# A change to a kernel

A Trainium2 kernel in Tile. Each change is traced through the code before it is run; then its result is given, and at the end why.

## The reference

~~~python
import math
import jax, jax.numpy as jnp
from jax import lax
import numpy as np
D_MODEL = 2048
BATCH = 1
SEQ = 256
DEPTH = 1
N_MEM = 256
BRANCH_W = 1024
N_BRANCH = 3
CHUNK = 128
SG_GROUPS = 8
SG_GROUP_W = BRANCH_W // SG_GROUPS
SSM_GROUP_W = 16
SSM_GROUPS = BRANCH_W // SSM_GROUP_W
SSM_STATE = 64
XA_HEADS = 4
XA_HEAD_DIM = BRANCH_W // XA_HEADS
N_IN = 7 * BRANCH_W + N_BRANCH * D_MODEL
EPS = 1e-6
DT_MIN = 1e-3
DT_MAX = 1e-1
EIG_CLIP = 1e-4
kernel_name = 'hybrid_sg_s5_memxattn_trunk'
def rms_norm(x, g):
    xf = x.astype(jnp.float32)
    y = xf * lax.rsqrt(jnp.mean(xf * xf, axis=-1, keepdims=True) + EPS)
    return (y * g.astype(jnp.float32)).astype(x.dtype)
def layer_norm(x, g, b):
    xf = x.astype(jnp.float32)
    mu = jnp.mean(xf, axis=-1, keepdims=True)
    xc = xf - mu
    y = xc * lax.rsqrt(jnp.mean(xc * xc, axis=-1, keepdims=True) + EPS)
    return (y * g.astype(jnp.float32) + b.astype(jnp.float32)).astype(x.dtype)
def spatial_gating(u, v, ln_g, ln_b, w_s, b_s):
    bsz, seq, _ = v.shape
    n_chunks = seq // CHUNK
    vn = layer_norm(v, ln_g, ln_b).reshape(bsz, n_chunks, CHUNK, SG_GROUPS, SG_GROUP_W)
    causal = jnp.tril(jnp.ones((CHUNK, CHUNK), dtype=bool))
    w = jnp.where(causal[None], w_s, 0).astype(vn.dtype)
    z = jnp.einsum('gts,bcsgd->bctgd', w, vn) + b_s.T[None, None, :, :, None].astype(vn.dtype)
    return u * z.reshape(bsz, seq, BRANCH_W)
def s5_branch(u, a_re, a_im, log_dt, b_re, b_im, c_re, c_im, d, glu_w, glu_b):
    bsz, seq, _ = u.shape
    f32 = jnp.float32
    uf = u.astype(f32).reshape(bsz, seq, SSM_GROUPS, SSM_GROUP_W)
    lam = lax.complex(jnp.minimum(a_re.astype(f32), -EIG_CLIP), a_im.astype(f32))
    dt = jnp.exp(log_dt.astype(f32))[:, None]
    lam_bar = jnp.exp(lam * dt)
    b_mat = lax.complex(b_re.astype(f32), b_im.astype(f32))
    b_bar = ((lam_bar - 1) / lam)[:, :, None] * b_mat
    c_mat = lax.complex(c_re.astype(f32), c_im.astype(f32))
    bu = jnp.einsum('bsgh,gph->bsgp', uf.astype(jnp.complex64), b_bar)
    a_el = jnp.broadcast_to(lam_bar, bu.shape)
    def combine(left, right):
        a_l, s_l = left
        a_r, s_r = right
        return a_r * a_l, a_r * s_l + s_r
    _, states = lax.associative_scan(combine, (a_el, bu), axis=1)
    y = jnp.einsum('bsgp,ghp->bsgh', states, c_mat).real + d.astype(f32) * uf
    y = jax.nn.gelu(y.reshape(bsz, seq, BRANCH_W)).astype(u.dtype)
    return y * jax.nn.sigmoid(y @ glu_w + glu_b)
def memory_cross_attention(q, mem_n, w_k, w_v):
    bsz, seq, _ = q.shape
    n_mem = mem_n.shape[1]
    qh = q.reshape(bsz, seq, XA_HEADS, XA_HEAD_DIM)
    k = (mem_n @ w_k).reshape(bsz, n_mem, XA_HEADS, XA_HEAD_DIM)
    v = (mem_n @ w_v).reshape(bsz, n_mem, XA_HEADS, XA_HEAD_DIM)
    scores = jnp.einsum('bshd,bmhd->bhsm', qh, k).astype(jnp.float32) * (XA_HEAD_DIM ** -0.5)
    p = jax.nn.softmax(scores, axis=-1).astype(v.dtype)
    o = jnp.einsum('bhsm,bmhd->bshd', p, v)
    return o.reshape(bsz, seq, BRANCH_W)
def hybrid_layer(x, mem, pre_g, post_g, mem_g, w_in, sg_ln_g, sg_ln_b, sg_w, sg_b,
                 a_re, a_im, log_dt, b_re, b_im, c_re, c_im, d, glu_w, glu_b,
                 xa_wk, xa_wv, w_branch, w_out):
    bsz, seq, _ = x.shape
    h = rms_norm(x, pre_g)
    proj = h @ w_in
    splits = [BRANCH_W * i for i in range(1, 8)]
    a_u, a_v, a_g, b_x, b_g, x_q, x_g, gate_logits = jnp.split(proj, splits, axis=-1)
    y_a = spatial_gating(a_u, a_v, sg_ln_g, sg_ln_b, sg_w, sg_b) * jax.nn.silu(a_g)
    y_b = s5_branch(b_x, a_re, a_im, log_dt, b_re, b_im, c_re, c_im, d, glu_w, glu_b) * jax.nn.silu(b_g)
    y_x = memory_cross_attention(x_q, rms_norm(mem, mem_g), xa_wk, xa_wv) * jax.nn.silu(x_g)
    ys = jnp.stack([y_a, y_b, y_x], axis=2)
    branch = jnp.einsum('bsnc,ncd->bsnd', ys, w_branch)
    gates = jax.nn.sigmoid(gate_logits.reshape(bsz, seq, N_BRANCH, D_MODEL))
    merged = jnp.sum(gates * branch, axis=2)
    out = merged @ w_out
    return x + rms_norm(out, post_g)
def setup_inputs(seed: int = 0) -> dict:
    key = jax.random.key(seed)
    ks = jax.random.split(key, 26)
    f32 = jnp.float32
    def nrm(k, shape, scale):
        return jax.random.normal(k, shape, f32) * scale
    L, D, W = DEPTH, D_MODEL, BRANCH_W
    G, H, P = SSM_GROUPS, SSM_GROUP_W, SSM_STATE
    x = nrm(ks[0], (BATCH, SEQ, D), 1.0)
    mem = nrm(ks[1], (BATCH, N_MEM, D), 1.0)
    pre_norm_g = 1.0 + nrm(ks[2], (L, D), 0.05)
    post_norm_g = 1.0 + nrm(ks[3], (L, D), 0.05)
    mem_norm_g = 1.0 + nrm(ks[4], (L, D), 0.05)
    w_in = nrm(ks[5], (L, D, N_IN), D ** -0.5)
    sg_ln_g = 1.0 + nrm(ks[6], (L, W), 0.05)
    sg_ln_b = nrm(ks[7], (L, W), 0.01)
    sg_w = nrm(ks[8], (L, SG_GROUPS, CHUNK, CHUNK), 0.5 * CHUNK ** -0.5)
    sg_b = 1.0 + nrm(ks[9], (L, SG_GROUPS, CHUNK), 0.1)
    ssm_a_re = -0.5 + nrm(ks[10], (L, G, P), 0.01)
    ssm_a_im = jnp.broadcast_to(math.pi * jnp.arange(P, dtype=f32), (L, G, P))
    ssm_log_dt = jax.random.uniform(ks[11], (L, G), f32, math.log(DT_MIN), math.log(DT_MAX))
    ssm_b_re = nrm(ks[12], (L, G, P, H), (2 * H) ** -0.5)
    ssm_b_im = nrm(ks[13], (L, G, P, H), (2 * H) ** -0.5)
    ssm_c_re = nrm(ks[14], (L, G, H, P), P ** -0.5)
    ssm_c_im = nrm(ks[15], (L, G, H, P), P ** -0.5)
    ssm_d = nrm(ks[16], (L, G, H), 0.5)
    glu_w = nrm(ks[17], (L, W, W), W ** -0.5)
    glu_b = nrm(ks[18], (L, W), 0.01)
    xa_wk = nrm(ks[19], (L, D, W), D ** -0.5)
    xa_wv = nrm(ks[20], (L, D, W), D ** -0.5)
    w_branch = nrm(ks[21], (L, N_BRANCH, W, D), W ** -0.5)
    w_out = nrm(ks[22], (L, D, D), D ** -0.5)
    return {'x': x, 'mem': mem, 'pre_norm_g': pre_norm_g, 'post_norm_g': post_norm_g,
            'mem_norm_g': mem_norm_g, 'w_in': w_in, 'sg_ln_g': sg_ln_g, 'sg_ln_b': sg_ln_b,
            'sg_w': sg_w, 'sg_b': sg_b, 'ssm_a_re': ssm_a_re, 'ssm_a_im': ssm_a_im,
            'ssm_log_dt': ssm_log_dt, 'ssm_b_re': ssm_b_re, 'ssm_b_im': ssm_b_im,
            'ssm_c_re': ssm_c_re, 'ssm_c_im': ssm_c_im, 'ssm_d': ssm_d, 'glu_w': glu_w,
            'glu_b': glu_b, 'xa_wk': xa_wk, 'xa_wv': xa_wv, 'w_branch': w_branch, 'w_out': w_out}
def reference(x, mem, pre_norm_g, post_norm_g, mem_norm_g, w_in, sg_ln_g, sg_ln_b, sg_w, sg_b,
              ssm_a_re, ssm_a_im, ssm_log_dt, ssm_b_re, ssm_b_im, ssm_c_re, ssm_c_im, ssm_d,
              glu_w, glu_b, xa_wk, xa_wv, w_branch, w_out):
    for l in range(DEPTH):
        x = hybrid_layer(x, mem, pre_norm_g[l], post_norm_g[l], mem_norm_g[l], w_in[l],
                         sg_ln_g[l], sg_ln_b[l], sg_w[l], sg_b[l],
                         ssm_a_re[l], ssm_a_im[l], ssm_log_dt[l], ssm_b_re[l], ssm_b_im[l],
                         ssm_c_re[l], ssm_c_im[l], ssm_d[l], glu_w[l], glu_b[l],
                         xa_wk[l], xa_wv[l], w_branch[l], w_out[l])
    return x
_drawn_inputs = setup_inputs
def setup_inputs(seed=0):
    import zlib
    import numpy as np
    out = dict(_drawn_inputs(seed))
    spreads = {}
    factors = {'mem_norm_g': 8.0,
     'sg_ln_g': 29.974,
     'sg_ln_b': 200.0,
     'ssm_a_re': 64.0,
     'ssm_a_im': 30.184,
     'ssm_log_dt': 30.504,
     'ssm_b_re': 41.464,
     'ssm_b_im': 41.36,
     'ssm_c_re': 41.208,
     'ssm_c_im': 41.704,
     'glu_w': 26.779,
     'glu_b': 200.0,
     'sg_b': 5.263,
     'ssm_d': 3.41}
    for name, (base, spread) in spreads.items():
        noise = np.random.default_rng([zlib.crc32(name.encode()), seed]).standard_normal(out[name].shape)
        drawn = base * np.exp(spread * noise) if base else spread * noise
        out[name] = __import__('jax').numpy.asarray(drawn.astype(out[name].dtype))
    for name, factor in factors.items():
        out[name] = (out[name] * factor).astype(out[name].dtype)
    return out
~~~

## The kernel

This version passes the check below. Parts that the changes do not touch are left out, as marked.

~~~python
import math
from contextlib import ExitStack
import concourse.bass as bass
import concourse.tile as tile
from concourse import mybir
from concourse.masks import make_identity
from concourse._compat import with_exitstack
F32 = mybir.dt.float32
F32R = mybir.dt.float32r
I32 = mybir.dt.int32
AF = mybir.ActivationFunctionType
ALU = mybir.AluOpType
AX = mybir.AxisListType
PSUM = bass.MemoryType.PSUM
P = 128
D = 2048
T = 256
W = 1024
NQ = 32
EPS = 1e-6
EIG_CLIP = 1e-4
LOG2E = 1.4426950408889634
LN2_HI = 0.693359375
LN2_LO = -2.12194440054690583e-4
INV2PI = 1.0 / (2.0 * math.pi)
PI2_1 = 6.28125
PI2_2 = 0.0019340515136718750
PI2_3 = 2.0 * math.pi - PI2_1 - PI2_2
RND = 12582912.0
AHEAD = 250
BEHIND = 0
RT = (0.5,0.8,0.3,0.7,0.1,0.6,1.35)
GELU_S = 2.0 * math.sqrt(2.0 / math.pi)
GELU_C = 0.044715
@with_exitstack
def trunk(ctx: ExitStack, tc: tile.TileContext, I, out):
    nc = tc.nc
    v, a, g, pe = nc.vector, nc.scalar, nc.gpsimd, nc.tensor
    const = ctx.enter_context(tc.tile_pool(name="const", bufs=1))
    big = ctx.enter_context(tc.tile_pool(name="big", bufs=1))
    rawp = ctx.enter_context(tc.tile_pool(name="rawp", bufs=3))
    hip = ctx.enter_context(tc.tile_pool(name="hip", bufs=3))
    wk = ctx.enter_context(tc.tile_pool(name="wk", bufs=2))
    s5p = ctx.enter_context(tc.tile_pool(name="s5p", bufs=2))
    s5c = ctx.enter_context(tc.tile_pool(name="s5c", bufs=1))
    accp = ctx.enter_context(tc.tile_pool(name="accp", bufs=2, space=PSUM))
    bup = ctx.enter_context(tc.tile_pool(name="bup", bufs=2, space=PSUM))
    yp = ctx.enter_context(tc.tile_pool(name="yp", bufs=1, space=PSUM))
    miscp = ctx.enter_context(tc.tile_pool(name="miscp", bufs=1, space=PSUM))
    n_ = [0]
    def nm(s):
        n_[0] += 1
        return f"{s}_{n_[0]}"
    def slot(tag, shape, dt=F32):
        return big.tile(shape, dt, tag=tag, name=nm(tag))
    def small(shape, dt=F32):
        s = nm("sm")
        return const.tile(shape, dt, tag=s, name=s)
    def load(src):
        t = rawp.tile([P, 2048], F32, tag="raw", name=nm("raw"))
        nc.sync.dma_start(out=t, in_=src)
        return t
    def split(src):
        hi = hip.tile([P, 1024], F32R, tag="hi", name=nm("hi"))
        lo = hip.tile([P, 1024], F32R, tag="lo", name=nm("lo"))
        with tc.high_priority(offset=AHEAD):
            split_to(hi, lo, src)
        return hi, lo
    def split_to(hi, lo, src):
        a.copy(out=hi, in_=src)
        v.tensor_tensor(out=lo, in0=src, in1=hi.bitcast(F32), op=ALU.subtract)
    def rsqrt(src, n):
        y = small([P, n])
        t = small([P, n])
        h = small([P, n])
        v.tensor_scalar(out=y.bitcast(I32), in0=src.bitcast(I32), scalar1=1, scalar2=None,
                        op0=ALU.arith_shift_right)
        v.tensor_scalar(out=y.bitcast(I32), in0=y.bitcast(I32), scalar1=-1.0, scalar2=float(0x5F3759DF),
                        op0=ALU.mult, op1=ALU.add)
        v.tensor_scalar(out=h, in0=src, scalar1=-0.5, scalar2=None, op0=ALU.mult)
        for _ in range(3):
            v.tensor_tensor(out=t, in0=y, in1=y, op=ALU.mult)
# ... lines 83 to 85 left out
    def acc_tile():
        return accp.tile([P, 2, 512], F32, tag="acc", name=nm("acc"))
    warm = const.tile([P, 1], F32, name="warm")
    g.memset(warm, 0.0)
    a.activation(out=warm, in_=warm, func=AF.Sigmoid)
    vecs = const.tile([P, 16 + 16 + 8 + 8], F32, name="vecs")
    nc.scalar.dma_start(out=vecs, in_=I["vecs"])
    g_pre, g_mem, d_s5, glu_b = vecs[:, 0:16], vecs[:, 16:32], vecs[:, 32:40], vecs[:, 40:48]
    def norm_split(src, gv, dst, k0):
        for k in range(len(dst)):
            kk = k0 + k
            r = src[:, k * T:(k + 1) * T]
            a.activation(out=dst[k][:, 0], in_=r, func=AF.Copy, scale=gv[:, kk:kk + 1])
            v.scalar_tensor_tensor(out=dst[k][:, 1], in0=r, scalar=gv[:, kk:kk + 1],
                                   in1=dst[k][:, 0].bitcast(F32), op0=ALU.mult, op1=ALU.subtract)
    def cm_mm(ps, wh, wl, hl, first, last):
        if not first:
            pe.matmul(ps[:, 0:T], lhsT=wl, rhs=hl[:, 0], start=False, stop=False)
        pe.matmul(ps, lhsT=wh, rhs=hl.rearrange("p h t -> p (h t)"), start=first, stop=last)
        if first:
            pe.matmul(ps[:, 0:T], lhsT=wl, rhs=hl[:, 0], start=False, stop=False)
    def tm_mm(ps, wh, wl, hl, ts_, first, last):
        pe.matmul(ps, lhsT=hl[:, 0, ts_], rhs=wh, start=first, stop=False)
        pe.matmul(ps, lhsT=hl[:, 0, ts_], rhs=wl, start=False, stop=False)
        pe.matmul(ps, lhsT=hl[:, 1, ts_], rhs=wh, start=False, stop=last)
    bg = [iter(()), 0.0, []]
    def bg_next(_):
        n = 0
        while True:
            c = next(bg[0], None)
            if c is None:
                print("left", n)
                return n
            n += 1
    def pump(credit):
        with tc.high_priority(offset=-BEHIND):
            pump_(credit)
    def pump_(credit):
        bg[1] += credit
        for gen in list(bg[2]):
            while True:
                c = next(gen, "end")
                if c == "end":
                    bg[2].remove(gen)
                    break
                if c is None:
                    break
                bg[1] -= c
        while bg[1] > 0:
            c = next(bg[0], None)
            if c is None:
                bg[1] = 0.0
                return
            bg[1] -= c
    rate = {"cm": 0.62, "tm": RT[6]}
    def cm_block(ps, raw, hl):
        for hf in range(2):
            wh, wl = split(raw[:, hf * 1024:(hf + 1) * 1024])
            for k in range(8):
                kk = hf * 8 + k
                cm_mm(ps, wh[:, k * P:(k + 1) * P], wl[:, k * P:(k + 1) * P], hl[kk], kk == 0, kk == 15)
            pump(rate["cm"])
    def tm_quarter(acc, raw, hl, kq, nk):
        for hf in range(2):
            wh, wl = split(raw[:, hf * 1024:(hf + 1) * 1024])
            for k in range(2):
                kk = kq * 4 + hf * 2 + k
                sl = slice(k * 512, (k + 1) * 512)
                for tb in range(2):
                    tm_mm(acc[tb], wh[:, sl], wl[:, sl], hl[kk], slice(tb * P, (tb + 1) * P), kk == 0, kk == nk - 1)
            pump(rate["tm"])
    def fold(ps, bc):
        t = wk.tile([P, 2, T], F32, tag="w0", name=nm("f"))
        a.copy(out=t, in_=ps[:, :, T:2 * T])
        v.tensor_tensor(out=t, in0=ps[:, :, 0:T], in1=t, op=ALU.add)
        return t
    def cm_pairs(src, nblk, hl, evac):
        for bp in range(nblk // 2):
            ps = acc_tile()
            for b in range(2):
                cm_block(ps[:, b], load(src[2 * bp + b]), hl)
            evac(bp, ps)
    xhl = [const.tile([P, 2, T], F32R, name=f"x{k}") for k in range(16)]
    u = slot("U", [P, 8, T])
    acc0 = [acc_tile(), acc_tile()]
    for pc in range(8):
        raw = rawp.tile([P, 2, 768], F32, tag="raw", name=nm("st"), padded_shape=[P, 2, 1024])
        wh = hip.tile([P, 2, 512], F32R, tag="hi", name=nm("hi"))
        wl = hip.tile([P, 2, 512], F32R, tag="lo", name=nm("lo"))
        parts = [slice(0, 1), slice(1, 2)] if pc == 0 else [slice(0, 2)]
        for q in parts:
            nc.sync.dma_start(out=raw[:, q], in_=I["start"][pc][:, q])
        for q in parts:
            for k in range(q.start, q.stop):
                norm_split(raw[:, k, 0:T], g_pre, xhl[2 * pc + k:2 * pc + k + 1], 2 * pc + k)
            split_to(wh[:, q], wl[:, q], raw[:, q, T:768])
            for k in range(q.start, q.stop):
                for b in range(4):
                    ws = slice(b * P, (b + 1) * P)
                    kk = 2 * pc + k
                    cm_mm(acc0[b // 2][:, b % 2], wh[:, k, ws], wl[:, k, ws], xhl[kk], kk == 0, kk == 15)
    ident = const.tile([P, P], F32, name="ident")
    make_identity(nc, ident)
    sp = const.tile([P, 3, NQ], F32, name="sp")
    Cin = [s5p.tile([P, NQ, 16], F32, tag="E", name=nm("Cin")) for _ in range(2)]
    def rms_sq(src):
        ss = small([P, 2])
        r = load(src)
        for hf in range(2):
            rr = r[:, hf * 1024:(hf + 1) * 1024]
            a.activation(out=rr, in_=rr, func=AF.Square, accum_out=ss[:, hf:hf + 1])
        return ss
    nrm = {}
    def rms_row(key, sss, targets):
        ss = small([P, 2])
        for tb in range(2):
            v.tensor_tensor(out=ss[:, tb:tb + 1], in0=sss[tb][:, 0:1], in1=sss[tb][:, 1:2], op=ALU.add)
        ms = small([P, 2])
        v.tensor_scalar(out=ms, in0=ss, scalar1=1.0 / D, scalar2=EPS, op0=ALU.mult, op1=ALU.add)
        yield 0.3
        yield None
        rstd = rsqrt(ms, 2)
        yield 0.8
        yield None
        ones = wk.tile([P, P], F32, tag="w1", name=nm("ones"), padded_shape=[P, 512])
        g.memset(ones, 1.0)
        dg = wk.tile([P, T], F32, tag="w1", name=nm("dg"), padded_shape=[P, 512])
        for tb in range(2):
# ... lines 214 to 217 left out
        ps = miscp.tile([P, 512], F32, tag="misc", name=nm("bc"))
        for tb in range(2):
            ts_ = slice(tb * P, (tb + 1) * P)
            pe.matmul(ps[:, ts_], lhsT=ones, rhs=dg[:, ts_], start=True, stop=True)
        bc = const.tile([P, 1, T], F32, name=f"bc_{key}")
        yield None
# ... lines 224 to 226 left out
        for t, m in targets:
            for i in range(4):
# ... lines 229 to 231 left out
                yield None
            nrm[m] = True
    def mul_to(dst, t, bc):
        v.tensor_tensor(out=dst, in0=t, in1=bc, op=ALU.mult)
    mh = [slot(f"H{i}", [P, 4, 2, T], F32R) for i in range(4)]
    mhl = [mh[k // 4][:, k % 4] for k in range(16)]
    def mem_half(hf):
        r = load(I["memT"][:, hf])
        with tc.high_priority(offset=AHEAD):
            norm_split(r, g_mem, mhl[hf * 8:hf * 8 + 8], hf * 8)
    def fold_u(d, ps):
        a.copy(out=d, in_=ps[..., T:2 * T])
        v.tensor_tensor(out=d, in0=ps[..., 0:T], in1=d, op=ALU.add)
    b45 = [bup.tile([P, 512], F32, tag="bu", name=f"bx{i}") for i in (4, 5)]
# ... lines 246 to 249 left out
    ps = acc_tile()
# ... lines 251 to 258 left out
    cbt = s5c.tile([P, NQ, 2, 32], F32, tag="cb", name="cb")
    g.memset(cbt, 0.0)
    NB = 16
    base = s5c.tile([P, NQ, 2, NB], F32, name="ebase")
    s5r = const.tile([P, NQ], F32, name="s5r")
    pwr = const.tile([P, 8, 2, NQ], F32, name="pwr")
    def tsc(o, i, s1, s2, o0, o1=ALU.bypass):
        v.tensor_scalar(out=o, in0=i, scalar1=s1, scalar2=s2, op0=o0, op1=o1)
    def tt(o, i0, i1, op):
        v.tensor_tensor(out=o, in0=i0, in1=i1, op=op)
    def stt(o, i0, s, i1, o0, o1):
        v.scalar_tensor_tensor(out=o, in0=i0, scalar=s, in1=i1, op0=o0, op1=o1)
    def s5_tables():
        cnt = [0]
        tS = [s5p.tile([P, 16, NQ], F32, tag="s", name=nm("tS"), bufs=4) for _ in range(3)]
        def st():
            cnt[0] += 1
            return tS[(cnt[0] - 1) // 16][:, (cnt[0] - 1) % 16, :]
# ... lines 277 to 335 left out
        cs = st()
# ... lines 337 to 362 left out
        t4 = [s5p.tile([P, NQ, 16], F32, tag="P1", name=nm("t4")) for _ in range(2)]
        q1 = [s5p.tile([P, NQ, NB], F32, tag="P2", name=nm("q1")) for _ in range(2)]
# ... lines 365 to 382 left out
        for lv in range(8):
            m = 1 << lv
            if m < NB:
                cr = pwr[:, lv, 0].unsqueeze(2).broadcast_to([P, NQ, m])
                ci = pwr[:, lv, 1].unsqueeze(2).broadcast_to([P, NQ, m])
                A, B = q1[0][:, :, 0:m], q1[1][:, :, 0:m]
# ... lines 389 to 404 left out
    def s5_load(q):
        rw = s5p.tile([P, 2, P], F32, tag="rw", name=nm("sb"))
        g.dma_start(out=rw, in_=I["s5b"][q])
        return rw
    def s5_prep(q, rw, hl):
        j = q % 4
        B4 = s5p.tile([P, 2, P], F32R, tag="B4", name=nm("B4"))
        U4 = s5p.tile([P, T], F32R, tag="U4", name=nm("U4"))
        if j == 0:
            hl = s5p.tile([P, 2, T], F32R, tag="uhl", name=nm("uhl"), bufs=1)
# ... lines 415 to 423 left out
    def e_start(q):
        E = s5p.tile([P, 2, T], F32, tag="E", name=nm("E"))
        a.copy(out=E[:, :, 0:NB], in_=base[:, q])
        return E
    def e_level(E, q, lv):
        m = 1 << lv
        cr, ci = pwr[:, lv, 0, q:q + 1], pwr[:, lv, 1, q:q + 1]
        t = wk.tile([P, 2, m], F32, tag="w2", name=nm("t"), padded_shape=[P, 2, P])
        a.activation(out=t, in_=E[:, :, 0:m], func=AF.Copy, scale=ci)
        stt(E[:, 0, m:2 * m], E[:, 0, 0:m], cr, t[:, 1, :], ALU.mult, ALU.subtract)
        stt(E[:, 1, m:2 * m], E[:, 1, 0:m], cr, t[:, 0, :], ALU.mult, ALU.add)
        return 0.13 + 2 * m * 0.00104
    def bu_mm(B4, U4):
        bu = bup.tile([P, 2, T], F32, tag="bu", name=nm("bu"))
        for ri in range(2):
            pe.matmul(bu[:, ri, :], lhsT=B4[:, ri, :], rhs=U4, start=True, stop=True)
        return bu
    def s5_main():
        yield from s5_tables()
        while "u" not in nrm:
            yield None
        B4, U4, hl = yield from s5_prep(0, s5_load(0), None)
        rw = s5_load(1)
        E = e_start(0)
        for lv in range(4, 8):
            yield e_level(E, 0, lv)
        bu = bu_mm(B4, U4)
        B4, U4, hl = yield from s5_prep(1, rw, hl)
        rw = s5_load(2)
        ss = []
        pend = None
        for q in range(NQ):
            nE = e_start(q + 1) if q + 1 < NQ else None
            Er = E[:, 0:1, :].broadcast_to([P, 2, T])
            Ei = E[:, 1:2, :].broadcast_to([P, 2, T])
            p1 = s5p.tile([P, 2, T], F32, tag="P1", name=nm("p1"))
            p2 = s5p.tile([P, 2, T], F32, tag="P2", name=nm("p2"))
            if nE is not None:
                yield e_level(nE, q + 1, 4)
            tt(p1, bu, Er, ALU.mult)
            tt(p2, bu, Ei, ALU.mult)
            yield 1.2
            if nE is not None:
                yield e_level(nE, q + 1, 5)
            tt(p1[:, 0], p1[:, 0], p2[:, 1], ALU.add)
            tt(p1[:, 1], p1[:, 1], p2[:, 0], ALU.subtract)
            yield 0.7
            nbu = bu_mm(B4, U4) if q + 1 < NQ else None
            if q + 2 < NQ:
                B4, U4, hl = yield from s5_prep(q + 2, rw, hl)
# ... lines 474 to 478 left out
            yield 1.2
            if pend is not None:
                yield from s5_gelu(*pend)
                pend = None
            if nE is not None:
                yield e_level(nE, q + 1, 6)
            tt(p1, p2, Er, ALU.mult)
            tt(p2, p2, Ei, ALU.mult)
            yield 1.2
            s = s5p.tile([P, 2, T], F32, tag="s", name=nm("s"), bufs=4)
            tt(s[:, 0], p1[:, 0], p2[:, 1], ALU.subtract)
            tt(s[:, 1], p1[:, 1], p2[:, 0], ALU.add)
            yield 0.7
            if nE is not None:
                yield e_level(nE, q + 1, 7)
            ss.append(s)
            if q % 4 == 3:
                cb = q // 4
                ps = yp.tile([P, T], F32, tag="y", name=nm("y"), padded_shape=[P, 512])
                for ri in range(2):
                    for j in range(4):
                        pe.matmul(ps[32 * j:32 * j + 32, :], lhsT=cbt[:, cb * 4 + j, ri, :], rhs=ss[j][:, ri, :],
                                  start=ri == 0, stop=ri == 1, tile_position=(0, 32 * j))
                pend = (cb, ps)
                ss = []
            E, bu = nE, nbu
        yield from s5_gelu(*pend)
    def s5_gelu(cb, ps):
        y = u[:, cb, :]
        stt(y, y, d_s5[:, cb:cb + 1], ps, ALU.mult, ALU.add)
        t = wk.tile([P, T], F32, tag="w2", name=nm("gl"))
        a.activation(out=t, in_=y, func=AF.Square)
        yield 0.35
        tsc(t, t, GELU_C, 1.0, ALU.mult, ALU.add)
        tt(t, t, y, ALU.mult)
        a.activation(out=t, in_=t, func=AF.Sigmoid, scale=GELU_S)
        yield 0.5
        tt(y, y, t, ALU.mult)
        yield 0.35
    qT = slot("X0", [P, 8, T])
    bg[0] = s5_main()
    ssx, ssm = [], []
    def evac_q(bp, ps):
        fold_u(qT[:, 2 * bp:2 * bp + 2, :], ps)
        if bp < 2:
            mem_half(bp)
        else:
            ssx.append(rms_sq(I["x"][bp - 2]))
        if bp == 3:
            bg[2].append(rms_row("x", ssx, ((u, "u"), (qT, "q"))))
    rate["cm"] = RT[0]
    cm_pairs(I["w_xq"], 8, xhl, evac_q)
    rate["cm"] = RT[1]
    kT = slot("M0", [P, 8, T])
    vv = slot("M1", [P, 2, W])
    def evac_k(bp, ps):
        fold_u(kT[:, 2 * bp:2 * bp + 2, :], ps)
        if bp < 2:
            ssm.append(rms_sq(I["mem"][bp]))
        if bp == 3:
            bg[2].append(rms_row("m", ssm, ((kT, "k"),)))
    def tm_rows(src, hl, dst, key):
        for n in range(2):
            acc = acc_tile()
            for kq in range(4):
                tm_quarter([acc[:, 0], acc[:, 1]], load(src[n, kq]), hl, kq, 16)
            for tb in range(2):
                a.activation(out=dst[:, tb, n * 512:(n + 1) * 512], in_=acc[:, tb], func=AF.Copy,
                             scale=nrm[key][0][:, tb:tb + 1])
    cm_pairs(I["wk"], 8, mhl, evac_k)
    tm_rows(I["wv"], mhl, vv, "m")
    rstd_x, rx2 = nrm["x"]
    sx = slot("H0", [P, 8, T])
    def silu(ps, d):
        mul_to(d, fold(ps, rx2), rx2)
        t = wk.tile([P, 2, T], F32, tag="w0", name=nm("sl"))
        a.activation(out=t, in_=d, func=AF.Sigmoid)
        v.tensor_tensor(out=d, in0=d, in1=t, op=ALU.mult)
    yX = [slot("H2", [P, 4, 2, T], F32R), slot("H3", [P, 4, 2, T], F32R)]
    pT = slot("H1", [P, 4, 2, T])
    def attn_scores(h):
        sc = miscp.tile([P, 2, T], F32, tag="misc", name=nm("sc"))
# ... lines 561 to 568 left out
        p = wk.tile([P, 2, T], F32, tag="w1", name=nm("p"))
# ... lines 570 to 576 left out
    def attn_t(h, p):
        tp = miscp.tile([P, 2, T], F32, tag="misc", name=nm("tp"))
        for mb in range(2):
            for qb in range(2):
                pe.transpose(tp[:, mb, qb * P:(qb + 1) * P], p[:, qb, mb * P:(mb + 1) * P], ident)
        a.copy(out=pT[:, h], in_=tp)
    def attn_out(h):
        po = miscp.tile([P, 2, T], F32, tag="misc", name=nm("po"))
        for c in range(2):
            for mb in range(2):
                pe.matmul(po[:, c, :], lhsT=vv[:, mb, (2 * h + c) * P:(2 * h + c + 1) * P], rhs=pT[:, h, mb, :],
                          start=mb == 0, stop=mb == 1)
        t = wk.tile([P, 2, T], F32, tag="w0", name=nm("o"))
        v.tensor_tensor(out=t, in0=po, in1=sx[:, 2 * h:2 * h + 2, :], op=ALU.mult)
        d = yX[h // 2][:, 2 * (h % 2):2 * (h % 2) + 2]
        split_to(d[:, :, 0], d[:, :, 1], t)
    prob = {}
    def evac_xg(bp, ps):
        silu(ps, sx[:, 2 * bp:2 * bp + 2, :])
        prob[bp] = attn_scores(bp)
        if bp:
            attn_t(bp - 1, prob[bp - 1])
# ... lines 599 to 601 left out
    def hls(tiles):
        return [tiles[k // 4][:, k % 4] for k in range(8)]
    def merge(n, yhl, hook, sink):
        for c in range(4):
            G = acc_tile()
# ... lines 607 to 611 left out
            sg = wk.tile([P, 2, 512], F32, tag="w0", name=nm("g"))
# ... lines 613 to 616 left out
            sink(c, sg, Bp)
    def csl(c):
        return slice(c * 512, (c + 1) * 512)
    def sink_first(c, sg, Bp):
        for tb in range(2):
            v.tensor_tensor(out=mg[tb][:, csl(c)], in0=Bp[:, tb], in1=sg[:, tb], op=ALU.mult)
    def sink_mid(c, sg, Bp):
        v.tensor_tensor(out=sg, in0=Bp, in1=sg, op=ALU.mult)
        for tb in range(2):
            v.tensor_tensor(out=mg[tb][:, csl(c)], in0=mg[tb][:, csl(c)], in1=sg[:, tb], op=ALU.add)
    def h0():
        attn_t(3, prob[3])
    def h1():
        attn_out(0)
        attn_out(1)
    def h2():
        attn_out(2)
        attn_out(3)
    mgk = {}
    class Lazy:
        def __getitem__(self, tb):
            if tb not in mgk:
                mgk[tb] = slot(f"M{tb}", [P, D])
            return mgk[tb]
# ... lines 641 to 653 left out
    def layer_norm():
        for tb in range(2):
# ... lines 656 to 661 left out
            ve = small([P, 1])
            v.tensor_scalar(out=ve, in0=mv[:, 1:2], scalar1=EPS, scalar2=None, op0=ALU.add)
            yield None
            rs = rsqrt(ve, 1)
            yield 1.0
            yield None
            for hf in range(2):
                h = slice(hf * 512, (hf + 1) * 512)
                tsc(vt[:, tb, h], vt[:, tb, h], mv[:, 0:1], rs, ALU.subtract, ALU.mult)
                tt(vt[:, tb, h], vt[:, tb, h], lnr[:, 0, h], ALU.mult)
                yield 0.9
# ... lines 673 to 675 left out
                yield None
    bg[2].append(layer_norm())
    yA = []
    def sg_z(bp):
        gg = 2 * bp
        ps = miscp.tile([P, 2, T], F32, tag="misc", name=nm("z"))
        for i in range(2):
            for tb in range(2):
                pe.matmul(ps[:, i, tb * P:(tb + 1) * P], lhsT=vt[:, tb, (gg + i) * P:(gg + i + 1) * P],
                          rhs=sg_wT[:, gg + i, :], start=True, stop=True)
        yield None
        t = wk.tile([P, 2, 2, P], F32, tag="w1", name=nm("zz"))
        for tb in range(2):
# ... lines 689 to 694 left out
        d = yA[bp // 2][:, 2 * (bp % 2):2 * (bp % 2) + 2]
        split_to(d[:, :, 0], d[:, :, 1], t)
        yield 1.2
    rate["cm"] = RT[3]
    cm_pairs(I["w_ag"], 8, xhl, lambda bp, ps: silu(ps, zT[:, 2 * bp:2 * bp + 2, :]))
    assert not bg[2] or next(bg[2][0], None) is None
    rate["cm"] = RT[4]
    yA += [slot("H3", [P, 4, 2, T], F32R), slot("X0", [P, 4, 2, T], F32R)]
    def evac_au(bp, ps):
        t = fold(ps, rx2)
        mul_to(t, t, rx2)
        d = zT[:, 2 * bp:2 * bp + 2, :]
        v.tensor_tensor(out=d, in0=d, in1=t, op=ALU.mult)
        bg[2].append(sg_z(bp))
    cm_pairs(I["w_au"], 8, xhl, evac_au)
    merge(0, hls(yA), {}, sink_mid)
    sb = slot("X0", [P, 8, T])
    rate["cm"] = RT[5]
    cm_pairs(I["w_bg"], 8, xhl, lambda bp, ps: silu(ps, sb[:, 2 * bp:2 * bp + 2, :]))
    sgB = [slot("H0", [P, D]), slot("H1", [P, D])]
    for c in range(4):
        G = acc_tile()
        for kq in range(4):
            tm_quarter([G[:, 0], G[:, 1]], load(I["w_gate"][1, c, kq]), xhl, kq, 16)
        for tb in range(2):
            a.activation(out=sgB[tb][:, csl(c)], in_=G[:, tb], func=AF.Sigmoid, scale=rstd_x[:, tb:tb + 1])
    rest = sum(bg_next(1e9) for _ in range(1))
    yg = [slot("H2", [P, 4, 2, T], F32R), slot("H3", [P, 4, 2, T], F32R)]
    for k in range(4):
        d = yg[k // 2][:, 2 * (k % 2):2 * (k % 2) + 2]
        split_to(d[:, :, 0], d[:, :, 1], u[:, 2 * k:2 * k + 2, :])
    ygl = hls(yg)
    yB = []
    for tag, n in (("s", 4), ("P1", 2), ("P2", 2)):
        yB += [s5p.tile([P, 2, T], F32R, tag=tag, name=nm("yB"), bufs=n) for _ in range(n)]
    for bp in range(4):
        ps = acc_tile()
        raw = load(I["glu"][bp])
        for b in range(2):
            wh, wl = split(raw[:, b * 1024:(b + 1) * 1024])
            for k in range(8):
                cm_mm(ps[:, b], wh[:, k * P:(k + 1) * P], wl[:, k * P:(k + 1) * P], ygl[k], k == 0, k == 7)
        t = fold(ps, None)
        for i in range(2):
            a.activation(out=t[:, i, :], in_=t[:, i, :], func=AF.Sigmoid, bias=glu_b[:, 2 * bp + i:2 * bp + i + 1])
        b = slice(2 * bp, 2 * bp + 2)
        v.tensor_tensor(out=t, in0=t, in1=u[:, b, :], op=ALU.mult)
        v.tensor_tensor(out=t, in0=t, in1=sb[:, b, :], op=ALU.mult)
        for i in range(2):
            d = yB[2 * bp + i]
            split_to(d[:, 0], d[:, 1], t[:, i])
    mm = {}
    def mm_tile(i):
        if i not in mm:
            mm[i] = slot(("H2", "H3", "U", "X0")[i], [P, 4, 2, T], F32R)
        return mm[i]
    for c in range(4):
        Bp = acc_tile()
        for kq in range(2):
            tm_quarter([Bp[:, 0], Bp[:, 1]], load(I["w_br"][1, c, kq]), yB, kq, 8)
        for tb in range(2):
            d = sgB[tb][:, csl(c)]
            v.tensor_tensor(out=d, in0=Bp[:, tb], in1=d, op=ALU.mult)
            v.tensor_tensor(out=mg[tb][:, csl(c)], in0=mg[tb][:, csl(c)], in1=d, op=ALU.add)
        for hf in range(2):
            tp = miscp.tile([P, 2, T], F32, tag="misc", name=nm("mt"))
            for i in range(2):
                db = c * 4 + hf * 2 + i
                for tb in range(2):
                    pe.transpose(tp[:, i, tb * P:(tb + 1) * P], mg[tb][:, db * P:(db + 1) * P], ident)
            d = mm_tile(c)[:, 2 * hf:2 * hf + 2]
            split_to(d[:, :, 0], d[:, :, 1], tp)
    mhl2 = [mm[k // 4][:, k % 4] for k in range(16)]
    gpost = s5c.tile([P, 1, D], F32, tag="cb", name="gpost")
    nc.scalar.dma_start(out=gpost, in_=I["g_post"].broadcast_to([P, 1, D]))
    xo = [slot("H0", [P, D]), slot("H1", [P, D])]
    for tb in range(2):
        nc.scalar.dma_start(out=xo[tb], in_=I["x"][tb])
    og = [slot("M0", [P, D]), slot("M1", [P, D])]
    ssq = small([P, 2, 4])
    ss = small([P, 2])
    for n in range(4):
        if n < 3:
            acc = acc_tile()
            at = [acc[:, 0], acc[:, 1]]
        else:
            at = [bup.tile([P, 512], F32, tag="bu", name=nm("oacc")) for _ in range(2)]
        for kq in range(4):
            tm_quarter(at, load(I["w_out"][n, kq]), mhl2, kq, 16)
        for tb in range(2):
            t = wk.tile([P, 512], F32, tag="w1", name=nm("sq"))
            a.activation(out=t, in_=at[tb], func=AF.Square, accum_out=ssq[:, tb, n:n + 1])
            v.tensor_tensor(out=og[tb][:, csl(n)], in0=at[tb], in1=gpost[:, 0, csl(n)], op=ALU.mult)
        if n == 2:
            v.tensor_reduce(out=ss, in_=ssq[:, :, 0:3], axis=AX.X, op=ALU.add)
            v.tensor_scalar(out=ss, in0=ss, scalar1=1.0 / D, scalar2=EPS, op0=ALU.mult, op1=ALU.add)
            a.activation(out=warm, in_=ss[:, 0:1], func=AF.Sqrt)
    ro = small([P, 2])
    ms = small([P, 2])
    rt = small([P, 2])
    for tb in range(2):
        c = slice(tb, tb + 1)
        a.activation(out=rt[:, c], in_=ssq[:, tb, 3:4], func=AF.Sqrt, scale=1.0 / D, bias=ss[:, c])
        v.scalar_tensor_tensor(out=ms[:, c], in0=ssq[:, tb, 3:4], scalar=1.0 / D, in1=ss[:, c], op0=ALU.mult,
                               op1=ALU.add)
        v.tensor_scalar(out=ms[:, c], in0=ms[:, c], scalar1=-0.5, scalar2=None, op0=ALU.mult)
        v.reciprocal(out=ro[:, c], in_=rt[:, c])
        stt(rt[:, c], ro[:, c], ms[:, c], ro[:, c], ALU.mult, ALU.mult)
        stt(ro[:, c], rt[:, c], 1.5, ro[:, c], ALU.add, ALU.mult)
    for n in range(4):
        for tb in range(2):
            ns = csl(n)
            v.scalar_tensor_tensor(out=og[tb][:, ns], in0=og[tb][:, ns], scalar=ro[:, tb:tb + 1], in1=xo[tb][:, ns],
                                   op0=ALU.mult, op1=ALU.add)
            nc.sync.dma_start(out=out[tb, :, ns], in_=og[tb][:, ns])
def layouts(inp):
    import numpy as np
    f = {k: np.asarray(x) for k, x in inp.items()}
    o = {}
    def cm(w):
        nb = w.shape[1] // 128
        kb = w.shape[0] // 128
        return np.ascontiguousarray(w.reshape(kb, 128, nb, 128).transpose(2, 1, 0, 3).reshape(nb, 128, kb * 128))
    def cm2(w):
        nb = w.shape[1] // 256
        kb = w.shape[0] // 128
        return np.ascontiguousarray(
            w.reshape(kb, 128, nb, 2, 128).transpose(2, 1, 3, 0, 4).reshape(nb, 128, 2 * kb * 128))
    def tm(w):
        nn = w.shape[1] // 512
        kq = w.shape[0] // 512
        return np.ascontiguousarray(w.reshape(kq, 4, 128, nn, 512).transpose(3, 0, 2, 1, 4).reshape(nn, kq, 128, 2048))
    def colT(m, n):
        return np.ascontiguousarray(
            m.T.reshape(n, 16 // n, 128, 256).transpose(2, 0, 1, 3).reshape(128, n, 4096 // n))
    x, mem = f["x"][0], f["mem"][0]
    o["x"] = x.reshape(2, 128, 2048)
    o["mem"] = mem.reshape(2, 128, 2048)
    o["memT"] = colT(mem, 2)
    def chv(z):
        return z.reshape(-1, 128).T
    o["vecs"] = np.ascontiguousarray(np.concatenate(
        [chv(f["pre_norm_g"][0]), chv(f["mem_norm_g"][0]), chv(f["ssm_d"][0].reshape(-1)), chv(f["glu_b"][0])], axis=1))
    w = f["w_in"][0]
    for i, n in enumerate(("w_au", "w_av", "w_ag", "w_bx", "w_bg", "w_xq", "w_xg")):
        c = w[:, i * 1024:(i + 1) * 1024]
        if n == "w_bx":
            o["start"] = np.ascontiguousarray(np.concatenate(
                [x.T.reshape(8, 2, 128, 256), c[:, :512].reshape(8, 2, 128, 512)], axis=3).transpose(0, 2, 1, 3))
            c = c[:, 512:]
        o[n] = tm(c) if n == "w_av" else cm(c)
    o["w_gate"] = np.stack([tm(w[:, 7168 + n * 2048:7168 + (n + 1) * 2048]) for n in range(3)])
    o["w_br"] = np.stack([tm(f["w_branch"][0, n]) for n in range(3)])
    o["wk"] = cm(f["xa_wk"][0])
    o["wv"] = tm(f["xa_wv"][0])
    o["glu"] = cm2(f["glu_w"][0])
    o["w_out"] = tm(f["w_out"][0])
    o["sg_wT"] = np.ascontiguousarray(f["sg_w"][0].transpose(2, 0, 1))
    o["sg_b"] = f["sg_b"][0].reshape(1, 8, 128)
    o["sg_ln"] = np.stack([f["sg_ln_g"][0], f["sg_ln_b"][0]]).reshape(1, 2, 1024)
    o["g_post"] = f["post_norm_g"][0].reshape(1, 1, 2048)
    def gp(z):
        return z.reshape(32, 128).T
    o["s5p"] = np.ascontiguousarray(np.stack(
        [gp(f["ssm_a_re"][0]), gp(f["ssm_a_im"][0]), gp(np.repeat(f["ssm_log_dt"][0][:, None], 64, axis=1))], axis=1))
    o["s5c"] = np.ascontiguousarray(np.stack(
        [f[n][0].transpose(0, 2, 1).reshape(32, 128, 16).transpose(1, 0, 2) for n in ("ssm_c_re", "ssm_c_im")], axis=1))
    bt = np.zeros((8, 4, 4, 2, 16, 2, 2, 64), np.float32)
    for r, n in enumerate(("ssm_b_re", "ssm_b_im")):
        b = f[n][0].reshape(8, 4, 2, 64, 16)
        for gl in range(2):
            for z in range(4):
                bt[:, :, z, gl, :, r, gl, :] = b[:, :, gl].transpose(0, 1, 3, 2)
    o["s5b"] = np.ascontiguousarray(
        bt.reshape(32, 128, 2, 128))
    return o
def kernel(**inputs):
    import numpy as np
    import concourse.bacc as bacc
    from concourse.bass_utils import run_bass_kernel_spmd
    arrays = {k: np.ascontiguousarray(x) for k, x in layouts(inputs).items()}
    nc = bacc.Bacc("TRN2", target_bir_lowering=False, num_devices=1)
    I = {k: nc.dram_tensor(k, x.shape, mybir.dt.from_np(x.dtype), kind="ExternalInput").ap()
         for k, x in arrays.items()}
    out = nc.dram_tensor("y_out", (2, 128, 2048), F32, kind="ExternalOutput").ap()
    with tile.TileContext(nc) as tc:
        trunk(tc, I, out)
    r = run_bass_kernel_spmd(nc, [arrays], core_ids=[0])
    return np.asarray(r.results[0]["y_out"]).reshape(1, 256, 2048)
~~~

## The check

Each version is built for the chip and then run in the instruction-level simulator with its race detector on. The run must end, and the outputs must be finite and agree with the reference within bounds. A version can fail by a data race, a semaphore race, a deadlock, NaN or inf, wrong values, a read of memory that it has not written, or a refusal by the build. The simulator fills memory that was never written with NaN and refuses most reads of bytes that still belong to an earlier tile. Tile gives a tile its slot at its first write; tiles of one tag take their slots in the order in which the code first writes them, while other ready work may be reordered; a deadlock over slots is found when the kernel is built.

## Change 1, to the kernel above

~~~diff
--- before.py
+++ after.py
@@ -8,6 +8,7 @@
 F32 = mybir.dt.float32
 F32R = mybir.dt.float32r
 I32 = mybir.dt.int32
+BF16 = mybir.dt.bfloat16
 AF = mybir.ActivationFunctionType
 ALU = mybir.AluOpType
 AX = mybir.AxisListType
@@ -29,6 +30,7 @@
 RND = 12582912.0
 AHEAD = 250
 BEHIND = 0
+NWARM = 8
 RT = (0.5,0.8,0.3,0.7,0.1,0.6,1.35)
 GELU_S = 2.0 * math.sqrt(2.0 / math.pi)
 GELU_C = 0.044715
@@ -165,6 +167,11 @@
             for b in range(2):
                 cm_block(ps[:, b], load(src[2 * bp + b]), hl)
             evac(bp, ps)
+    wz = wk.tile([P, 512], BF16, tag="w1", name="wz", padded_shape=[P, 1024])
+    g.memset(wz, 0.0)
+    wps = miscp.tile([P, 512], F32, tag="misc", name="wps")
+    for _ in range(NWARM):
+        pe.matmul(wps, lhsT=wz[:, 0:P], rhs=wz, start=True, stop=True)
     xhl = [const.tile([P, 2, T], F32R, name=f"x{k}") for k in range(16)]
     u = slot("U", [P, 8, T])
     acc0 = [acc_tile(), acc_tile()]
@@ -174,7 +181,11 @@
         wl = hip.tile([P, 2, 512], F32R, tag="lo", name=nm("lo"))
         parts = [slice(0, 1), slice(1, 2)] if pc == 0 else [slice(0, 2)]
         for q in parts:
-            nc.sync.dma_start(out=raw[:, q], in_=I["start"][pc][:, q])
+            if pc == 0:
+                nc.sync.dma_start(out=raw[:, q, 0:T], in_=I["start"][pc][:, q, 0:T])
+                nc.sync.dma_start(out=raw[:, q, T:768], in_=I["start"][pc][:, q, T:768])
+            else:
+                nc.sync.dma_start(out=raw[:, q], in_=I["start"][pc][:, q])
         for q in parts:
             for k in range(q.start, q.stop):
                 norm_split(raw[:, k, 0:T], g_pre, xhl[2 * pc + k:2 * pc + k + 1], 2 * pc + k)
@@ -493,6 +504,8 @@
                 yield e_level(nE, q + 1, 7)
             ss.append(s)
             if q % 4 == 3:
+                yield None
+                yield None
                 cb = q // 4
                 ps = yp.tile([P, T], F32, tag="y", name=nm("y"), padded_shape=[P, 512])
                 for ri in range(2):
@@ -771,41 +784,66 @@
     for tb in range(2):
         nc.scalar.dma_start(out=xo[tb], in_=I["x"][tb])
     og = [slot("M0", [P, D]), slot("M1", [P, D])]
-    ssq = small([P, 2, 4])
+    ssq = small([P, 2, 5])
     ss = small([P, 2])
-    for n in range(4):
-        if n < 3:
-            acc = acc_tile()
-            at = [acc[:, 0], acc[:, 1]]
-        else:
-            at = [bup.tile([P, 512], F32, tag="bu", name=nm("oacc")) for _ in range(2)]
+    def evac_out(tb, ps, n, cs):
+        t = wk.tile([P, cs.stop - cs.start], F32, tag="w1", name=nm("sq"), padded_shape=[P, 512])
+        a.activation(out=t, in_=ps, func=AF.Square, accum_out=ssq[:, tb, n:n + 1])
+        v.tensor_tensor(out=og[tb][:, cs], in0=ps, in1=gpost[:, 0, cs], op=ALU.mult)
+    for n in range(3):
+        acc = acc_tile()
         for kq in range(4):
-            tm_quarter(at, load(I["w_out"][n, kq]), mhl2, kq, 16)
+            tm_quarter([acc[:, 0], acc[:, 1]], load(I["w_out"][n, kq]), mhl2, kq, 16)
         for tb in range(2):
-            t = wk.tile([P, 512], F32, tag="w1", name=nm("sq"))
-            a.activation(out=t, in_=at[tb], func=AF.Square, accum_out=ssq[:, tb, n:n + 1])
-            v.tensor_tensor(out=og[tb][:, csl(n)], in0=at[tb], in1=gpost[:, 0, csl(n)], op=ALU.mult)
-        if n == 2:
-            v.tensor_reduce(out=ss, in_=ssq[:, :, 0:3], axis=AX.X, op=ALU.add)
-            v.tensor_scalar(out=ss, in0=ss, scalar1=1.0 / D, scalar2=EPS, op0=ALU.mult, op1=ALU.add)
-            a.activation(out=warm, in_=ss[:, 0:1], func=AF.Sqrt)
+            evac_out(tb, acc[:, tb], n, csl(n))
+    def tm_k(ps, wh, wl, k, tb):
+        tm_mm(ps, wh, wl, mhl2[k], slice(tb * P, (tb + 1) * P), k == 0, k == 15)
+    acc = acc_tile()
+    for kh in range(2):
+        raw = load(I["w_out3"][0, kh])
+        for hf in range(2):
+            wh, wl = split(raw[:, hf * 1024:(hf + 1) * 1024])
+            for k in range(4):
+                for tb in range(2):
+                    tm_k(acc[:, tb, 0:T], wh[:, k * T:(k + 1) * T], wl[:, k * T:(k + 1) * T], kh * 8 + hf * 4 + k, tb)
+    for tb in range(2):
+        evac_out(tb, acc[:, tb, 0:T], 3, slice(1536, 1792))
+    v.tensor_reduce(out=ss, in_=ssq[:, :, 0:4], axis=AX.X, op=ALU.add)
+    v.tensor_scalar(out=ss, in0=ss, scalar1=1.0 / D, scalar2=EPS, op0=ALU.mult, op1=ALU.add)
+    a.activation(out=warm, in_=ss[:, 0:1], func=AF.Sqrt)
+    wks = []
+    for kh in range(2):
+        raw = load(I["w_out3"][1, kh])
+        for hf in range(2):
+            src = raw[:, hf * 1024:(hf + 1) * 1024]
+            if kh == 0 and hf == 0:
+                for i in range(2):
+                    wh = s5p.tile([P, 512], F32R, tag="s", name=nm("wh"), bufs=4)
+                    wl = s5p.tile([P, 512], F32R, tag="s", name=nm("wl"), bufs=4)
+                    split_to(wh, wl, src[:, i * 512:(i + 1) * 512])
+                    wks += [(wh[:, k * T:(k + 1) * T], wl[:, k * T:(k + 1) * T]) for k in range(2)]
+            else:
+                wh, wl = split(src)
+                wks += [(wh[:, k * T:(k + 1) * T], wl[:, k * T:(k + 1) * T]) for k in range(4)]
+    at = [bup.tile([P, 512], F32, tag="bu", name=nm("oacc")) for _ in range(2)]
     ro = small([P, 2])
     ms = small([P, 2])
     rt = small([P, 2])
     for tb in range(2):
+        ps = at[tb][:, 0:T]
+        for k in range(16):
+            tm_k(ps, wks[k][0], wks[k][1], k, tb)
         c = slice(tb, tb + 1)
-        a.activation(out=rt[:, c], in_=ssq[:, tb, 3:4], func=AF.Sqrt, scale=1.0 / D, bias=ss[:, c])
-        v.scalar_tensor_tensor(out=ms[:, c], in0=ssq[:, tb, 3:4], scalar=1.0 / D, in1=ss[:, c], op0=ALU.mult,
-                               op1=ALU.add)
-        v.tensor_scalar(out=ms[:, c], in0=ms[:, c], scalar1=-0.5, scalar2=None, op0=ALU.mult)
+        evac_out(tb, ps, 4, slice(1792, 2048))
+        a.activation(out=rt[:, c], in_=ssq[:, tb, 4:5], func=AF.Sqrt, scale=1.0 / D, bias=ss[:, c])
+        stt(ms[:, c], ssq[:, tb, 4:5], 1.0 / D, ss[:, c], ALU.mult, ALU.add)
+        tsc(ms[:, c], ms[:, c], -0.5, None, ALU.mult)
         v.reciprocal(out=ro[:, c], in_=rt[:, c])
         stt(rt[:, c], ro[:, c], ms[:, c], ro[:, c], ALU.mult, ALU.mult)
         stt(ro[:, c], rt[:, c], 1.5, ro[:, c], ALU.add, ALU.mult)
-    for n in range(4):
-        for tb in range(2):
+        for n in range(4):
             ns = csl(n)
-            v.scalar_tensor_tensor(out=og[tb][:, ns], in0=og[tb][:, ns], scalar=ro[:, tb:tb + 1], in1=xo[tb][:, ns],
-                                   op0=ALU.mult, op1=ALU.add)
+            stt(og[tb][:, ns], og[tb][:, ns], ro[:, c], xo[tb][:, ns], ALU.mult, ALU.add)
             nc.sync.dma_start(out=out[tb, :, ns], in_=og[tb][:, ns])
 def layouts(inp):
     import numpy as np
@@ -848,7 +886,10 @@
     o["wk"] = cm(f["xa_wk"][0])
     o["wv"] = tm(f["xa_wv"][0])
     o["glu"] = cm2(f["glu_w"][0])
-    o["w_out"] = tm(f["w_out"][0])
+    wo = f["w_out"][0]
+    o["w_out"] = tm(wo[:, :1536])
+    o["w_out3"] = np.ascontiguousarray(
+        wo[:, 1536:].reshape(2, 8, 128, 2, 256).transpose(3, 0, 2, 1, 4).reshape(2, 2, 128, 2048))
     o["sg_wT"] = np.ascontiguousarray(f["sg_w"][0].transpose(2, 0, 1))
     o["sg_b"] = f["sg_b"][0].reshape(1, 8, 128)
     o["sg_ln"] = np.stack([f["sg_ln_g"][0], f["sg_ln_b"][0]]).reshape(1, 2, 1024)
~~~

### Trace

1. Hunks in order.
   - `BF16` and `NWARM = 8` are added.
   - Warm-up: `wz` (wk tag `w1`), `wps` (miscp tag `misc`), eight bf16 matmuls.
   - The start DMA for `pc == 0` is split at column T.
   - Two `yield None` are added in `s5_main` before the `yp` matmuls at `q % 4 == 3`.
   - `ssq` grows to [P,2,5], `evac_out` is added, and the fourth output block becomes two 256-column halves. The second half uses `wks` from s5p tag `s` and tags `hi`/`lo`, with PSUM tag `bu`.
   - The layout splits `w_out` into 1536 columns plus `w_out3`.

2. Warm-up. `wz` is [P,512] bf16 padded to 1024 elements, 2048 B, the size of the other `w1` tiles. `g.memset(wz, 0.0)` writes all 512 columns before any matmul reads them. `wps` is 512 fp32, one bank, and the eight matmuls each use start=True and are never read. Both operands are bf16 in SBUF and the output is fp32 in PSUM, which the Trainium skill's PSUM page allows. The next `misc` tile only waits for PE. Nothing is wrong here.

3. Start DMA. For `pc == 0`, q is 0:1 and then 1:2. Columns 0:256 and 256:768 cover all 768, and `norm_split` reads 0:T while `split_to` reads T:768. Each byte read has a writer.

4. Output blocks 0 to 2. `w_out` is `tm(wo[:, :1536])`: nn = 3, kq = 4, and the loop uses n = 0..2. `evac_out` writes `ssq[:, tb, n]` for n = 0,1,2. The tile `t` has 512 columns, padded to the same 512.

5. `w_out3` layout. Rows reshape to (2,8,128), columns to (2,256), and the transpose gives (column half, kh, p, k, 256). In `load(I["w_out3"][0, kh])`, half hf holds k = 4hf..4hf+3 at 256 each, and the kernel uses index `kh*8 + hf*4 + k`. First index 0, middle 0+4+1 = 5, last 8+4+3 = 15. These match, and start and stop fall on 0 and 15. `acc[:, 0]` and `acc[:, 1]` are separate banks, so interleaving the two groups over tb does not clear the other's written-bits.

6. Does `wks` run out of slots? kh=0, hf=0 takes wh, wl, wh, wl: four `s` slots of 2048 B, with bufs=4. The other three splits take three `hi` and three `lo`, bufs=3 each. None is requested afterwards. Older `hi`/`lo` tiles end with the preceding matmuls, which do not need the new ones. The list has 2+2+4+4+4 = 16 entries in k order. For tb = 0 and tb = 1 all sixteen are read, and no slot cycle appears in these lines.

7. Tail arithmetic. `ssq` columns 0..3 are written before `tensor_reduce` over 0:4, and column 4 before its Sqrt. `ss` holds the sum/D + EPS, and the bias adds it. Column slices 1536:1792 and 1792:2048 complete `og`. `at` takes `bu`, one bank per tb. `stt` and `tsc` are defined earlier. The final loop finishes tb=0 before tb=1, with each `ro[:, c]` written first. The values are as before.

8. The two `yield None` in `s5_main`. Who consumes them? In `pump_`: `c = next(bg[0], None)`, `if c is None: bg[1] = 0.0; return`. A yielded None discards credit but the generator stays alive. The other consumer is `bg_next`, called once through `range(1)`: `c = next(bg[0], None)`, `if c is None: print("left", n); return n`. It cannot tell a yielded None from exhaustion. In the earlier code the printed None in `s5_main` is the `"u" not in nrm` loop, long past by then. Now eight groups, q = 3, 7, ..., 31, each yield two. So the drain is complete only if the generator has already passed both Nones of q = 31.

9. Has it? Credits before the drain, taking `RT[2]` = 0.3 for the partly unseen xg part and `RT[6]` = 1.35 for tm:
   - xq 16×0.5 = 8.0
   - wk 16×0.8 = 12.8
   - wv 16×1.35 = 21.6
   - xg 4.8
   - first merge 48×1.35 = 64.8
   - av 21.6
   - ag 11.2
   - au 1.6
   - merge 0 64.8
   - bg 9.6
   - branch 1 gates 32×1.35 = 43.2

   The sum is about 264.

10. Printed costs. Per q: 1.2+0.7+1.2+1.2+0.7 = 5.0, plus `e_level` 4..7 = 0.163+0.197+0.263+0.396 = 1.02. Over 32 q that is about 192.6, and eight `s5_gelu` at 1.2 add 9.6, giving 202. The queue `bg[2]` takes at least 2.2 (two `rms_row`), 5.6 (`layer_norm`) and 4.8 (`sg_z`), giving 215. Unseen are the yields of `s5_tables` and of 32 `s5_prep` calls.

11. Credit lost to the new lines: the first None of a group discards what remains of the pump, and the second takes a whole pump, 1.35 on a tm part. Eight groups lose roughly 10 to 15. About 250 remain against 215 plus the long table code and 32 preps. A margin near 35 is easily used: 0.6 per prep is 19, and tables of 16 or more exhaust it. The `print("left", n)` also shows that the drain is meant to find work. This step is an estimate, as the deciding yields are left out.

12. Consequence if work is left before q = 31's Nones. `bg_next` returns at the first None. Next traced is `split_to(..., u[:, 2*k:2*k+2, :])` for k = 0..3, which reads all of `u`. `u[:, 7]` (or more channels) has been scaled by the norm but has not received `stt(y, y, d_s5..., ps...)` nor the gelu. Its bytes are written and finite, so no NaN and no unwritten read. The glu block uses them as matmul input, and `t * u` uses them too. The remaining work resumes in the `tm_quarter` pumps of `w_br[1]`, after those readers in program order, so Tile orders it as a later write.

13. Could that late work deadlock? The yB tiles want the four `s` slots that `ss` still holds when stopped at q = 31. The `yp` matmuls that release them depend only on `ss`, `cbt` and the `y` bank, not on yB, and ready work may be reordered. `mm_tile(2)` waits on `u`, whose late gelu depends on that same ready matmul. No cycle is visible for a stop at q = 31. A stop at q = 27 would add `P1`/`P2` requests behind yB, which are freed by branch matmuls that do not need them. A deadlock is possible only through less certain paths.

14. Weighing. Warm-up, DMA split, `w_out3` and `wks` all close. The fault that can be met is the drain cut short by a yielded None, leaving the last S5 channels without scan output and gelu before GLU. It depends on leftover work, which the credit sum makes likely but not certain. The forecast is finite but wrong values; failing that, a pass.

Verdict before the run: it gives wrong values (chance of passing: 35 in 100).

### Result

The version gave wrong values.

~~~text
output 0 (1, 256, 2048): relative error 2.976e-02 (under 2e-2 is asked for); farthest at (0, 66, 677): -2.210371255874634 for -1.7558941841125488
~~~

## Trying a fix

Steps 8 and 12 found this. The 2.976e-02 relative error is finite, and so is the farthest value, -2.2104 for -1.7559 at (0, 66, 677); column 677 lies outside the `w_out3` columns, so the shared input is likely wrong. `bg_next` must drain past None to exhaustion; this keeps both new yields.

~~~diff
--- before.py
+++ after.py
@@ -115,6 +115,6 @@
         n = 0
         while True:
-            c = next(bg[0], None)
-            if c is None:
+            c = next(bg[0], "end")
+            if c == "end":
                 print("left", n)
                 return n
~~~

With its own end mark, `bg_next` runs every remaining group of `s5_main`, including the gelu of q = 31, before `split_to` reads `u`. The loop could spin only at `"u" not in nrm`, which was passed long before. More work is traced before the GLU tiles take tags `s`, `P1` and `P2`, but that is the earlier version's order. A second fault hidden in the new tail remains possible, though its indices and slot counts close. Chance of passing: 90 in 100.

The patched version passed the check.

The run confirms that draining past None cures the fault; the patched version was not run on a chip. The patch places the rest of the S5 work before the readers of `u`, which then wait for it, and gives up no part of the change: `pump_` still pauses at both Nones. The printed count `n` now includes Nones. The drain could instead be mended where `rest` is computed, by iterating `bg[0]` to its end. Which group was left remains unshown, and no run tested the other hunks alone.

## Why change 1 failed

A consumer that must exhaust a generator may not use as its end mark a value that the generator yields. This follows from the code: `next(bg[0], None)` gives None in both cases, and `range(1)` makes no second call. Before the change no such None stood late in the printed part of `s5_main`; the one there waits for `"u"`. The wrong order is fixed in the instruction stream, so a chip would compute wrong values too.

The trace in hindsight. The forecast was right. Steps 8 and 12 decided it, and both hold. Recounted, the credits sum to 264.0; the printed costs are 192.6 for 32 q, 9.6 for the gelus and 12.6 for the side queue, about 215 in all. Steps 9 to 11 rested on left-out lines: the xg, av and merge pumps and the yields of `s5_tables` and `s5_prep`. The runs settle the doubt of step 11, since only the drain's end test differs in the patched version, so work was left. They also settle step 13's for the stop that occurred, since the failing version was built and ran to the end. Whether that stop was at q = 31 or earlier stays open.

To carry over. When a `yield None` is added to a generator of background work, check every consumer, above all the final drain, for a None that it takes as exhaustion, and add up whether work can still be left at that point.
